# A change to a kernel

A Trainium2 kernel in raw Bass. Each change is traced through the code before it is run; then its result is given, and at the end why.

## The inputs

From the reference program:

~~~python
D_MODEL = 1024
BATCH = 1
SEQ = 256
DEPTH = 2
N_EVEN = (DEPTH + 1) // 2
N_ODD = DEPTH // 2
MLSTM_HEADS = 4
MLSTM_HEAD_DIM = 128
MLSTM_W = MLSTM_HEADS * MLSTM_HEAD_DIM
MLSTM_CHUNK = 128
CONV_K = 4
NSA_HEADS = 8
NSA_GROUPS = 2
NSA_HPG = NSA_HEADS // NSA_GROUPS
NSA_HEAD_DIM = 64
NSA_W = NSA_HEADS * NSA_HEAD_DIM
NSA_KV_W = NSA_GROUPS * NSA_HEAD_DIM
CMP_LEN = 32
CMP_STRIDE = 16
CMP_HIDDEN = 128
SEL_BLOCK = 64
SEL_TOPK = 16
WINDOW = 512
Q_BLOCK = 128
ROPE_THETA = 500000.0
ROPE_DIM = NSA_HEAD_DIM // 4
EVEN_MIX_W = MLSTM_W + NSA_W
MLSTM_SPLITS = (MLSTM_W,) * 5 + (MLSTM_HEADS, MLSTM_HEADS)
NSA_SPLITS = (NSA_W,) + (NSA_KV_W,) * 6 + (3 * NSA_HEADS, NSA_W)
MLSTM_COLS = sum(MLSTM_SPLITS)
NSA_COLS = sum(NSA_SPLITS)
EVEN_IN_COLS = MLSTM_COLS + NSA_COLS
HGRN_HEADS = 8
HGRN_HEAD_DIM = 128
HGRN_W = HGRN_HEADS * HGRN_HEAD_DIM
HGRN_CHUNK = 64
ODD_IN_COLS = 4 * HGRN_W
EPS = 1e-6
NEG = -1e30
DEPTH_2 = 1
N_META = 16
BLOCK = 128
HEAD_DIM = 64
D_FF = 2816
def setup_inputs(seed=0):
    out = dict(first_inputs(seed))
    for name, value in second_inputs(seed + 1).items():
        if name != "x":
            out[name + "_2"] = value
    return out
def setup_inputs(seed=0):
    import zlib
    import numpy as np
    out = dict(_drawn_inputs(seed))
    spreads = {}
    factors = {'mlstm_conv_b': 8.0,
     'mlstm_head_norm': 8.0,
     'nsa_q_norm': 8.0,
     'nsa_k_norm': 8.0,
     'cmp_k_pos': 8.0,
     'cmp_v_pos': 3.322,
     'hgrn_head_norm': 4.989,
     'ffn1_norm_2': 7.26,
     'mix_norm_2': 4.452,
     'rwkv_w_up_2': 4.806,
     'rwkv_k_k_2': 200.0,
     'rwkv_k_a_2': 3.846,
     'rwkv_lnx_w_2': 195.586,
     'rwkv_lnx_b_2': 194.794,
     'ffn2_norm_2': 27.916,
     'final_norm_2': 22.902}
    for name, (base, spread) in spreads.items():
        noise = np.random.default_rng([zlib.crc32(name.encode()), seed]).standard_normal(out[name].shape)
        drawn = base * np.exp(spread * noise) if base else spread * noise
        out[name] = __import__('jax').numpy.asarray(drawn.astype(out[name].dtype))
    for name, factor in factors.items():
        out[name] = (out[name] * factor).astype(out[name].dtype)
    return out
~~~

## The kernel

This version passes the check below. Parts that the changes do not touch are left out, as marked.

~~~python
from contextlib import ExitStack
import numpy as np
import concourse.bass as bass
from concourse import mybir
F32 = mybir.dt.float32
F32R = mybir.dt.float32r
BF16 = mybir.dt.bfloat16
U32 = mybir.dt.uint32
ALU = mybir.AluOpType
ACT = mybir.ActivationFunctionType
AX = mybir.AxisListType
P = 128
D = 1024
KT = D // P
T = 256
TM = 16
TT = T + TM
# ... lines 18 to 68 left out
G_P = G_F1 + GU_UNITS + KT
# ... lines 70 to 73 left out
MM_BANKS = 4
# ... lines 75 to 81 left out
    at, out = 0, {}
# ... lines 83 to 86 left out
VEC, NVEC = _offsets([
    ("norm0", 8), ("norm1", 8), ("ffn1", 8), ("mix", 8), ("ffn2", 8), ("final", 8),
# ... lines 89 to 100 left out
def constants():
# ... lines 102 to 113 left out
    def rope(pos):
        half = 8
        inv = (500000.0 ** (-np.arange(half, dtype=np.float32) / np.float32(half))).astype(np.float32)
# ... lines 117 to 158 left out
def pack(i):
# ... lines 160 to 175 left out
    at = [0]
# ... lines 177 to 200 left out
    for half in EO_HALVES:
        for m in range(0, KT, 2):
            for i in range(2):
                stream[at[0]].reshape(P, KT, P)[:, 4 * i:4 * i + 4, :] = w_out[list(half), :, m + i, :].transpose(1, 0, 2)
# ... lines 205 to 211 left out
    for j in range(P_UNITS):
        if P_RWKV[j] is None:
            kind, m = P_STICK[j]
            at0 = 512 * "qkv".index(kind) + m * P
            unit(w_in[:, at0:at0 + P])
        elif P_RWKV[j] < 12:
# ... lines 218 to 221 left out
    for half in PO_HALVES:
        for m in range(0, KT, 2):
            for i in range(2):
                stream[at[0]].reshape(P, KT, P)[:, 4 * i:4 * i + 4, :] = w_out[list(half), :, m + i, :].transpose(1, 0, 2)
# ... lines 226 to 232 left out
    col("norm0", f["norm_w"][0])
    col("norm1", f["norm_w"][1])
    for name, key in (("ffn1", "ffn1_norm_2"), ("mix", "mix_norm_2"), ("ffn2", "ffn2_norm_2"), ("final", "final_norm_2"),
# ... lines 236 to 278 left out
        "log1p", "nqk_sq", "hx_sq", "hx_th", "hx_f", "kc_sq", "gates_th", "nz_th", "kc_rs", "cmp_e", "qk_th",
        "mh_sq", "oz_th", "mh_rs", "lb_th", "f_th", "f_log", "q_th", "z_th", "hg_sq", "hg_sq2", "hg_rs", "hg_rs2",
        "lora_th", "g_th", "decay_th", "a_th", "kk_sq", "kk_rs", "e_c", "e_cx", "e_nc", ),
    "VectorE": (
        "logf", "hx_arg", "gelu_ready", "kc_n", "kc_ready", "cmp_sub", "cmp_p", "lb_arg", "f_read",
        "q_ready", "kk_raw", "kk_n2", "cum", "cum_x", "bonus_in", "g_in", "bonus_out"),
}
def groups_at(b):
    return (0, 1, 2) if b < TM else (0, 1)
def level_count(li, g):
    return sum(len(groups_at(b)) for b in RW_LEVELS[:li]) + g + 1
def last_level(g):
# ... lines 291 to 297 stand in the diff
    if G_E <= g < G_E + E_UNITS:
        return even_unit(g - G_E) + 1
    for g0, u0 in ((G_EO, U_EO), (G_PO, U_PO)):
        if g0 <= g < g0 + KT:
            return u0 + 4 + (g - g0) // 2 + 1
    for g0, u0, n in ((G_H, U_H, H_UNITS), (G_HO, U_HO, KT),
                      (G_F1, U_F1, GU_UNITS), (G_P, U_P, P_UNITS), (G_F2, U_F2, GU_UNITS)):
        if g0 <= g < g0 + n:
            return u0 + (g - g0) + 1
    g0, u0 = (G_F1, U_F1) if g < G_P else (G_F2, U_F2)
    m = g - g0 - GU_UNITS
    return u0 + GU_UNITS + (FT * (m + 1) - 1) // KT + 1
def program(nc, stream, vec_d, row_d, mat_d, cst_d, x_d, out_d):
    with ExitStack() as ctx:
        def sb(name, shape, dt=F32, at=ctx):
            return at.enter_context(nc.sbuf_tensor(name, shape, dt))
        sems = {}
        def S(name):
            for engine, names in ONCE.items():
                if name in names:
                    name = engine + "_once"
            if name not in sems:
                sems[name] = ctx.enter_context(nc.semaphore(name))
            return sems[name]
        def once(name):
            for names in ONCE.values():
                if name in names:
                    return S(name), names.index(name) + 1
# ... lines 326 to 330 left out
        xT = sb("xT", [P, KT, TT])
# ... lines 332 to 337 left out
        sq = sb("sq", [P, KT, TT])
# ... lines 339 to 347 left out
        ps = ctx.enter_context(nc.psum_tensor("ps", [P, 8, 512], F32))
# ... lines 349 to 359 left out
        flat_sq = sq[:].rearrange("p a b -> p (a b)")[:, 0:8 * T]
# ... lines 361 to 394 left out
        early.close()
        hA = sb("hA", [P, 8, 2, P], at=hg)
        fK = sb("fK", [P, 8, T], at=hg)
        fQ = sb("fQ", [P, 8, T], at=hg)
        fZ = mixT[:, :, TM:TT]
        fC = flat_sq
        ivt = sb("ivt", [P, 2, D], at=hg)
        dif = sb("dif", [P, 2, 8 * T], at=hg)
        qkl = sb("qkl", [P, 2, 8 * T], at=hg)
        lbs = sb("lbs", [P, 6, 8], at=hg)
        hX = sb("hX", [P, 8, P], at=hg)
# ... lines 406 to 412 stand in the diff
        fhalf = sb("fhalf", [P, TT], at=ff)
        ff.close()
        mx = ExitStack()
        pr = sb("pr", [P, 14, 1 + TT], at=mx)
        pA = sb("pA", [P, 4, TT], at=mx)
        pK = sb("pK", [P, 4, TT], at=mx)
        pT = sb("pT", [P, 4, TT], at=mx)
        yT = sb("yT", [P, 4, TT], at=mx)
        eL = sb("eL", [P, 4, 5], at=mx)
        state = sb("state", [P, 2, 4, 64], at=mx)
        AR = hT[:].rearrange("p (m w) t -> p m w t", w=2)
        BK = sq[:].rearrange("p (m w) t -> p m w t", w=2)
# ... lines 425 to 440 left out
        rN = sb("rN", [P, 2, 17, 64], at=rw)
        rX = sb("rX", [P, 17, 64], at=rw)
        rWA = sb("rWA", [P, 17, P], at=rw)
        rUM = rWA
        tokv = sb("tokv", [P, 17, 64], at=rw)
        tokb = rN[:].rearrange("p w q t -> p (w q t)")[:, 0:2048].rearrange("p (w g) -> p w g", w=2)
        phi = sb("phi", [P, 3, 4, 64], at=rw)
        rR = rN0[:].rearrange("p q t -> p (q t)").rearrange("p (j t) -> p j t", j=4)
        rw.close()
        tail = pT[:].rearrange("p a b -> p (a b)")
        tailA = tail[:, 0:128].rearrange("p (w t) -> p w t", w=2)
# ... lines 452 to 457 stand in the diff
            return vec[:, VEC[name] + i:VEC[name] + i + 1]
        def C(name, n=P, rows=P):
            at = CST[name]
            return cst[0:rows, at:at + n] if at < CST1 else cst1[0:rows, at - CST1:at - CST1 + n]
        def mid(ap, n):
            return ap.unsqueeze(1).broadcast_to([ap.shape[0], n, ap.shape[-1]])
        def end(ap, n):
            return ap.unsqueeze(2).broadcast_to([ap.shape[0], ap.shape[1], n])
        def in_order(eng, own):
            n = {}
            def step(ins, sem=own):
                key = next((e for e, names in ONCE.items() if sem in names), sem)
                n[key] = n.get(key, 0) + 1
                assert key == sem or once(sem)[1] == n[key], sem
                ins.then_inc(S(sem), 1)
                eng.wait_ge(S(sem), n[key])
# ... lines 474 to 476 left out
        def _(sp):
            for k in range(0, KT, 2):
                sp.dma_start(xT[:, k:k + 2, :], x_d[:, k:k + 2, :]).then_inc(S(f"x_in{k // 2}"), 16)
# ... lines 480 to 488 left out
            with sp.Fori(1, rounds) as it:
                for s in range(SLOTS):
                    sp.wait_ge(S("w_split"), it * SLOTS + (s + 1 - SLOTS))
                    sp.dma_start(ring[:, s, :], stream[it * SLOTS + s]).then_inc(S(f"w_ready{s}"), 16)
# ... lines 493 to 495 left out
            for k in range(0, KT, 2):
                sp.wait_ge(S("norm_h"), (len(NORMS) - 1) * KT + k + 2)
# ... lines 498 to 500 left out
        def _(pool):
            def low(s, u):
                pool.wait_ge(S("w_high"), u + 1)
                nc.gpsimd.tensor_tensor(wlo[:, s, :], ring[:, s, :], whi[:, s, :].bitcast(F32),
                                        ALU.subtract).then_inc(S("w_split"), 1)
            def lows(u0, u1):
                r0, r1 = -(-u0 // SLOTS), u1 // SLOTS
                for u in range(u0, r0 * SLOTS):
                    low(u % SLOTS, u)
                if r1 > r0:
                    with pool.Fori(r0, r1) as it:
                        for s in range(SLOTS):
                            low(s, it * SLOTS + s)
                for u in range(r1 * SLOTS, u1):
                    low(u % SLOTS, u)
            def decays(lev):
# ... lines 517 to 522 left out
                if lev < 8:
                    nc.gpsimd.tensor_tensor(d, cv, cv[:, :, b - 1:b].broadcast_to([P, n, 2 * b]), ALU.subtract).then_inc(S("lev_d"), 1)
                else:
                    nc.gpsimd.tensor_tensor(d[:, :, 0:b], cv[:, :, 0:b], cv[:, :, b - 1:b].broadcast_to([P, n, b]),
                                            ALU.subtract).then_inc(S("lev_d"), 1)
# ... lines 528 to 557 left out
        def _(pe):
# ... lines 559 to 567 left out
            def bank(g):
                if g >= MM_BANKS:
                    who = OWNER[g - MM_BANKS]
                    pe.wait_ge(S("drained_" + who), drained(who, g - MM_BANKS))
                return g % MM_BANKS
# ... lines 573 to 579 left out
            def feature_pair(u, g, t0, ready, tag=None):
                xh, xl = acts(tag)
# ... lines 582 to 604 left out
            def norm(tag, n):
                i = NORMS.index(tag)
                if i == 0:
                    pe.wait_ge(S("early_in"), 32)
                elif tag not in LATE:
                    filler(1)
                pe.wait_ge(S("norm_sum"), sums_up_to(tag))
                m = mm(ps[:, 7, 0:n], C("ones"), sq[:, 0, 0:n], True, SUMMED[tag] == KT)
                for k in range(SUMMED[tag], KT):
                    pe.wait_ge(S("norm_sq"), KT * i + k + 1)
                    m = mm(ps[:, 7, 0:n], C("ones"), sq[:, k, 0:n], False, k == KT - 1)
                m.then_inc(S("norm_ss"), 1)
                if tag in ("norm1", "mix"):
                    filler(3)
            def even_in():
                ready = ("norm_h", 0)
# ... lines 621 to 624 left out
                for j in range(2, E_UNITS):
                    if j in E_PAIRS:
                        token_pair(even_unit(j), G_E + j, ready)
                    elif j - 1 not in E_PAIRS:
# ... lines 629 to 671 left out
            def compress():
                pe.wait_ge(S("xc_ready"), 10)
                for kind in range(2):
                    for half in range(2):
                        wh, wl = weights(U_C + 2 * kind + half)
                        for j in range(8):
                            at = 8 * half + j
# ... lines 679 to 733 left out
            def mlstm_back(h):
                pe.wait_ge(S("mlstm_st"), h + 1)
                if h == 0:
                    pe.wait_ge(S("att_o"), 8)
                    pe.wait_ge(S("drained_v"), drained("v", G_E + E_V + 3))
# ... lines 739 to 815 left out
            def project(u0, g0, nth, t0):
                feature_pair(u0, g0, t0, ("mix_split", nth * KT))
                for m in range(2, KT):
                    feature_tile(u0 + m, g0 + m, t0, ("mix_split", nth * KT))
            def project_halves():
                for h, half in enumerate(EO_HALVES):
                    for m in range(4):
                        wh, wl = weights(U_EO + 4 * h + m)
                        b = bank(G_EO + m) if h == 0 else (G_EO + m) % MM_BANKS
                        for i in range(2):
                            for n, k in enumerate(half):
# ... lines 827 to 832 left out
            def hgrn_in():
                ready = ("norm_h", KT)
                feature_pair(U_H, G_H, TM, ready)
                for j in range(2, H_UNITS):
                    if H_OWNER[j] == "a":
                        feature_tile(U_H + j, G_H + j, TM, ready)
                    elif (j - H_IV) % 2 == 0:
                        token_pair(U_H + j, G_H + j, ready)
            def hgrn():
                for lev in range(9):
                    q = qkl[:, lev % 2, :].rearrange("p (h t w) -> p h t w", h=8, t=2)
                    pe.wait_ge(S("lev_qk"), 2 * lev + 2)
                    if lev < 8:
                        b0 = 4 * ((lev + 1) % 2)
                        if lev == 1:
                            pe.wait_ge(S("drained_a"), drained("a", G_HO - 1))
                            pe.wait_ge(S("drained_v"), drained("v", G_HO - 1))
# ... lines 850 to 880 left out
                m.then_inc(S("hg_ss2"), 1)
            def ffn(tag, u0, g0, first, c0):
                d0 = drained("v", g0 - 1)
                xh, xl = acts(tag)
                def gate_up(it, f4):
                    for j in range(2 * f4, 2 * f4 + 2):
                        pe.wait_ge(S("w_split"), it * 8 + (u0 + j + 1))
                        pe.wait_ge(S("drained_v"), it * 8 + (d0 + j - 3))
                        s = (u0 + j) % SLOTS
                        for k in range(KT):
                            at = slice(k * P, (k + 1) * P)
# ... lines 892 to 897 stand in the diff
                    gate_up(0, f4)
                with pe.Fori(1, FT // 4) as it:
                    for f4 in range(4):
                        gate_up(it, f4)
                for f4 in range(FT % 4):
                    gate_up(FT // 4, f4)
                for m in range(KT):
                    b = bank(g0 + GU_UNITS + m)
                    for k in range(FT):
                        n = m * FT + k
                        u = u0 + GU_UNITS + n // KT
# ... lines 909 to 915 stand in the diff
                            last.then_inc(S("w_used"), 1)
            def mixed(h, m):
                wh, wl = weights(U_PO + 4 * h + m)
                b = (G_PO + m) % MM_BANKS
                for i in range(2):
                    for n, k in enumerate(PO_HALVES[h]):
                        pe.wait_ge(S("mix_split"), 2 * KT + 4 * h + n + 1)
                        last = mm3(ps[:, b, i * T:(i + 1) * T], wh[:, 4 * i + n, :], wl[:, 4 * i + n, :],
                                   aH[:, k, TM:TT], aL[:, k, TM:TT], h == 0 and i == 0 and n == 0, h == 1 and n == 3)
                last.then_inc(S("w_used"), 1)
            def mixer_in():
                between = {3: decay_rates, 5: learning_rates, 8: key_lengths}
                feature_pair(U_P, G_P, 0, ("norm_h", 3 * KT))
                for j in range(2, P_UNITS):
                    feature_tile(U_P + j, G_P + j, 0, ("norm_h", 3 * KT))
# ... lines 931 to 999 left out
            def rwkv():
# ... lines 1001 to 1022 left out
                pe.wait_ge(S("drained_v"), drained("v", G_P + P_UNITS - 1))
# ... lines 1024 to 1193 left out
            norm("norm0", T)
            even_in()
            project_halves()
            norm("norm1", T)
            hgrn_in()
            hgrn()
            project(U_HO, G_HO, 1, TM)
            ffn("ffn1", U_F1, G_F1, 0, 0)
            norm("mix", TT)
            mixer_in()
            rwkv()
            ffn("ffn2", U_F2, G_F2, FT, TM)
            norm("final", T)
        @block.scalar
        def _(act):
            step, act_n = in_order(act, "act_step")
            def func(out, in_, f, sem="act_step", **kw):
# ... lines 1211 to 1221 stand in the diff
                func(rstd[:, 0:n], rstd[:, 0:n], ACT.Exp, "norm_rstd", scale=-0.5)
                if tag == "norm0":
                    high(1)
                if tag in ("norm0", "norm1", "mix"):
                    for k in range(KT):
                        act.wait_ge(S("norm_x"), ("norm0", "norm1", "mix").index(tag) * KT + k + 1)
                        func(aH[:, k, TT - n:TT], hT[:, k, TT - n:TT], ACT.Copy, "norm_hi")
            def mix_high(ready, seen, tiles, c0):
                for i, k in enumerate(tiles):
                    act.wait_ge(S(ready), seen + i + 1)
                    func(aH[:, k, c0:TT], mixT[:, k, c0:TT], ACT.Copy, "mix_hi")
            def norm0():
                nc.scalar.preload_act_table_set(LOG_EXP)
                for k in range(KT):
                    act.wait_ge(S(f"x_in{k // 2}"), 16)
                    square("norm0", k, TM, T)
                high(0)
                act.wait_ge(S("setup"), 5)
                norm("norm0", T)
                for u in range(2, SLOTS):
                    high(u)
            def squares_behind(tag, u0, n_units, g0, c0, n):
                nc.scalar.preload_act_table_set(LOG_EXP)
                k = 0
                for u in range(u0, u0 + n_units):
                    while k < KT and used_by(g0 + k) <= u + 1:
                        square(tag, k, c0, n)
# ... lines 1249 to 1251 left out
                if tag in LATE:
                    ahead(u0 + n_units - 1)
                norm(tag, n)
                if tag not in LATE:
                    ahead(u0 + n_units - 1)
            def ahead(u, it=0):
# ... lines 1258 to 1260 left out
                act.wait_ge(S("w_used"), it * 8 + (u + 1))
                high(v, it)
            def high(v, it=0):
                act.wait_ge(S(f"w_ready{v % SLOTS}"), it * (8 // SLOTS * 16) + 16 * (v // SLOTS + 1))
# ... lines 1265 to 1268 left out
            before_norm = {"norm1": ("drained_v", drained("v", G_EO - 1)), "ffn1": ("drained_v", drained("v", G_HO - 1)),
                           "mix": ("drained_v", drained("v", G_F1 + GU_UNITS - 1)), "ffn2": ("drained_v", drained("v", G_PO - 1)),
                           "final": ("drained_v", drained("v", G_F2 + GU_UNITS - 1))}
            def drain(g, out, width=T, bias=None, rows=P):
                act.wait_ge(S("w_used"), used_by(g))
                kw = {"bias": bias} if bias is not None else {}
                func(out, ps[0:rows, g % MM_BANKS, 0:width], ACT.Identity, "drained_a", **kw)
            def even_in():
# ... lines 1277 to 1285 left out
                for j in range(E_UNITS):
                    if E_QK <= j < E_QK + 8:
                        convolved(j)
                    elif E_OWNER[j] == "a":
                        drain(G_E + j, dst[j], bias=V("ev_b", j))
# ... lines 1291 to 1302 left out
                    if j == 25:
                        act.wait_ge(S("drained_v"), drained("v", G_E + E_QK + 7))
# ... lines 1305 to 1325 left out
            def convolved(j):
                g, m = G_E + j, j - E_QK
                now = ps[:, g % MM_BANKS, 0:T]
                act.wait_ge(S("w_used"), used_by(g))
                func(now, now, ACT.Identity, bias=V("ev_b", j))
                func(qk[:, m, :], now, ACT.Identity, "conv_start", scale=V("conv_w", 4 * m + 3), bias=V("conv_b", m))
            def masks():
# ... lines 1333 to 1336 left out
                func(later_bf[:], C("nge"), ACT.Identity, "masks", scale=-BIG, bias=eps[:, 4:5])
            def queries_sq():
                func(rs[:], nqk[:], ACT.Square, "nqk_sq")
# ... lines 1340 to 1344 left out
            def hidden():
                ahead_of(U_C, C_UNITS)
                func(hx[:, 1, :], ps[0:2 * NCMP, 6, 0:2 * P], ACT.Square)
                func(hx[:, 1, :], hx[:, 1, :], ACT.Identity, "hx_sq", scale=0.044715, bias=eps[0:2 * NCMP, 2:3])
# ... lines 1349 to 1353 left out
            def second_layer():
# ... lines 1355 to 1357 left out
                func(kct[:, 1, :], kct[:, 0, :], ACT.Square, "kc_sq")
# ... lines 1359 to 1372 left out
            def mlstm(m):
# ... lines 1374 to 1386 left out
                else:
                    act.wait_ge(S("mlstm_h"), 4)
                    func(rs[:, 0:4, :], hm[:], ACT.Square, "mh_sq")
# ... lines 1390 to 1405 left out
            def hgrn_in():
                act.wait_ge(*once("lb_arg"))
                func(lbs[:, 0, :], lbs[:, 0, :], ACT.Tanh, "lb_th", scale=0.5)
                for j in range(H_UNITS):
                    if H_OWNER[j] == "a":
                        dst, bias, m = ((fF, "fp_b", j), (fQ, "qp_b", j - H_Q), (fZ, "z_b", j - H_Z0 - (8 if j > H_Z0 else 0)))[min(j // 8, 2)]
                        drain(G_H + j, dst[:, m, :], bias=V(bias, m))
# ... lines 1413 to 1421 left out
                        if j == H_UNITS - 2:
                            powers((0,))
            def powers(levels):
                for lev in levels:
                    b = (LEVELS + (P,))[lev]
                    act.wait_ge(S("lev_d"), lev + (1 if lev < 7 else 2))
                    d = dif[:, lev % 2, :].rearrange("p (n w) -> p n w", w=2 * b)
                    func(d[:, :, 0:b], d[:, :, 0:b], ACT.Exp, "lev_e", scale=-1.0)
                    func(d[:, :, b:], d[:, :, b:], ACT.Exp, "lev_e")
            def hgrn():
                powers(range(1, 8))
# ... lines 1433 to 1438 stand in the diff
                         ("hg_sq", "hg_sq2")[i])
                for i in range(2):
                    act.wait_ge(*once(("hg_ss", "hg_ss2")[i]))
                    r = dif[:, 1, i * 1024:(i + 1) * 1024]
                    func(r, ps[:, 2 * i:2 * i + 2, :].rearrange("p a b -> p (a b)"), ACT.Ln, scale=1.0 / P, bias=eps[:, 0:1])
                    func(r, r, ACT.Exp, ("hg_rs", "hg_rs2")[i], scale=-0.5)
                mix_high("mix_x", KT, range(KT), TM)
            def ffn(u0, g0, first, c0):
                d0 = drained("v", g0 - 1)
                def gate(it, f4):
                    ahead(u0 + 2 * f4, it)
                    act.wait_ge(S("ffn_gate"), it * 4 + (first + f4 + 1))
                    act.wait_ge(S("drained_v"), it * 8 + (d0 + 2 * f4 + 1 - 8))
                    nc.scalar.activation(fth[:, f4, c0:TT], ps[:, (g0 + 2 * f4) % MM_BANKS, 0:TT - c0], ACT.Tanh,
                                         scale=0.5).then_inc(S("ffn_th"), 1)
                    ahead(u0 + 2 * f4 + 1, it)
                with act.Fori(0, FT // 4) as it:
                    for f4 in range(4):
                        gate(it, f4)
                for f4 in range(FT % 4):
                    gate(FT // 4, f4)
                act.wait_ge(S("ffn_th"), first + FT)
            def mixer_in():
                def lora():
                    act.wait_ge(S("drained_v"), drained("v", G_P + 1))
                    func(pr[0:32, 12, 1:1 + TT], pr[0:32, 12, 1:1 + TT], ACT.Tanh, "lora_th")
                    func(pr[:, 13, 1:1 + TT], pr[:, 13, 1:1 + TT], ACT.Tanh, "g_th", scale=0.5)
                def decay_rates():
                    act.wait_ge(*once("lora_w"))
                    for j in range(4):
                        func(pD[:, j, :], ps[:, 4 + j, 0:TT], ACT.Tanh, "decay_th" if j == 3 else "act_step", scale=0.5, bias=V("w0", j))
                def learning_rates():
                    act.wait_ge(*once("lora_a"))
                    for j in range(4):
                        func(pA[:, j, :], ps[:, 4 + j, 0:TT], ACT.Tanh, "a_th" if j == 3 else "act_step", scale=0.5, bias=V("a0", j))
                def key_squares():
                    nc.scalar.preload_act_table_set(LOG_EXP)
                    act.wait_ge(*once("kk_raw"))
                    func(pT[:], pK[:], ACT.Square, "kk_sq")
# ... lines 1478 to 1493 left out
                for j in range(P_UNITS):
                    act.wait_ge(S("w_used"), used_by(G_P + j))
                    now = ps[:, (G_P + j) % MM_BANKS, 0:TT]
# ... lines 1497 to 1499 left out
                    else:
                        if n_shift == 0:
                            act.wait_ge(S("sb_pad"), 3)
                        if n_shift >= 4:
                            before = [g for g in range(j) if P_RWKV[g] is not None][n_shift - 4]
                            act.wait_ge(S("drained_v"), drained("v", G_P + before))
                        func(pS[:, n_shift % 4, 1:1 + TT], now, ACT.Identity, "shift", scale=V("mu", P_RWKV[j]))
# ... lines 1507 to 1530 left out
            def rwkv():
# ... lines 1532 to 1567 left out
                for j in range(4):
                    act.wait_ge(S("gn_d"), j + 1)
                    func(pT[:, j, TM:TT], yT[:, j, TM:TT], ACT.Square, "gn_sq")
# ... lines 1571 to 1578 left out
            norm0()
            even_in()
            memory_out()
            squares_behind("norm1", U_EO + 2, KT - 2, G_EO, TM, T)
            hgrn_in()
            hgrn()
            squares_behind("ffn1", U_HO, KT, G_HO, 0, TT)
            ffn(U_F1, G_F1, 0, 0)
            squares_behind("mix", U_F1 + GU_UNITS, DN_UNITS, G_F1 + GU_UNITS, 0, TT)
            mixer_in()
            rwkv()
            squares_behind("ffn2", U_PO + 1, KT - 1, G_PO, TM, T)
            ffn(U_F2, G_F2, FT, TM)
            squares_behind("final", U_F2 + GU_UNITS, DN_UNITS, G_F2 + GU_UNITS, TM, T)
        @block.vector
        def _(dve):
            step, dve_n = in_order(dve, "dve_step")
            def tt(out, a, b, op, sem="dve_step"):
                step(nc.vector.tensor_tensor(out, a, b, op), sem)
            def ts(out, a, s1, s2, op0, op1=None, sem="dve_step"):
                if op1 is None:
                    step(nc.vector.tensor_scalar(out, a, s1, s2, op0), sem)
                else:
                    step(nc.vector.tensor_scalar(out, a, s1, s2, op0, op1), sem)
            def stt(out, a, s, b, op0, op1, sem="dve_step"):
# ... lines 1604 to 1610 stand in the diff
            def norm(tag, c0, n, w):
                i = NORMS.index(tag) * KT
                first = tag == "norm0"
                if first:
                    for k in range(1, SUMMED[tag]):
                        add_square(tag, k, n)
                    dve.wait_ge(S("early_in"), 32)
                    scaled_vectors()
                    low(0)
                dve.wait_ge(S("norm_rstd"), NORMS.index(tag) + 1)
                split = tag != "final"
                lag = 1 if first else 2
                for j in range(KT + lag):
                    if j < KT:
                        nc.vector.scalar_tensor_tensor(out=hT[:, j, c0:c0 + n], in0=xT[:, j, c0:c0 + n], scalar=V(w, j),
                                                       in1=rstd[:, 0:n], op0=ALU.mult, op1=ALU.mult)\
                            .then_inc(S("norm_x" if split else "norm_h"), 1)
                    if first and j == 1:
                        low(1)
                    if split and j >= lag:
                        k = j - lag
                        dve.wait_ge(S("norm_hi"), i + k + 1)
# ... lines 1633 to 1638 stand in the diff
            def mix_split(k, c0):
                step(nc.vector.tensor_copy(aH[:, k, c0:TT], mixT[:, k, c0:TT]))
                tt(aL[:, k, c0:TT], mixT[:, k, c0:TT], aH[:, k, c0:TT].bitcast(F32), ALU.subtract, "mix_split")
            def setup():
                for j, v in enumerate((EPS, LNX_EPS, 1.0, 10 * float(np.log(2.0)), -BIG)):
                    step(nc.vector.memset(eps[:, j:j + 1], v), "setup")
            def scaled_vectors():
                for name, n, f in (("w0", 8, 0.5), ("mnorm", 4, 0.25), ("hnorm", 8, 0.5), ("nqk", 4, 0.125)):
                    ts(vec[:, VEC[name]:VEC[name] + n], vec[:, VEC[name]:VEC[name] + n], f, None, ALU.mult, sem="setup")
                ts(vec[:, VEC["nmu"]:VEC["nmu"] + 14], vec[:, VEC["mu"]:VEC["mu"] + 14], -1.0, 1.0, ALU.mult, ALU.add, sem="setup")
            def drain_pair(g, outs, off):
                dve.wait_ge(S("w_used"), used_by(g + 1))
                for j, out in enumerate(outs):
                    src = ps[:, (g + 1) % MM_BANKS, :].rearrange("p (t u n) -> p t u n", t=2, u=2)[:, :, j, :]
                    tt(out, src, mid(row[:, off + j * P:off + (j + 1) * P], 2), ALU.add, "drained_v")
            def convolved(j):
                g, m = G_E + j, j - E_QK
                dve.wait_ge(S("conv_start"), m + 1)
                for tap in range(3):
                    lag = 3 - tap
                    stt(qk[:, m, lag:T], ps[:, g % MM_BANKS, 0:T - lag], V("conv_w", 4 * m + tap), qk[:, m, lag:T], ALU.mult, ALU.add,
                        "drained_v" if tap == 2 else "dve_step")
            def even_in():
                between = {4: (small_columns,), 5: (forget,), 6: (gate_columns,), 8: (gate_maxima, compress), 10: (normalized, hidden),
                           11: (rotated,), 15: (kc_n, gated), 16: (kc_rot,), 18: (compressed,)}
                for j in range(E_UNITS):
# ... lines 1665 to 1675 left out
                    if j == 27:
                        dve.wait_ge(*once("qk_th"))
                        for m in range(2):
                            stt(qk[:, 4 * m:4 * m + 4, :], th[:, 4 * m:4 * m + 4, :], 1.0, qk[:, 4 * m:4 * m + 4, :], ALU.add, ALU.mult, "qk_ready")
                    if j in ML_AT:
                        mlstm(ML_AT[j])
                    if j == 32:
                        for n in range(4):
                            at = mixT[:, 4 + n, TM:TT]
                            dve.wait_ge(S("mix_hi"), n + 1)
                            tt(fxL[:, 4 + n, TM:TT], at, fxH[:, 4 + n, TM:TT].bitcast(F32), ALU.subtract, "mix_split")
                dve.sem_inc(S("mix_x"), 4)
                dve_n["mix_x"] = 4
                dve.wait_ge(*once("mh_sq"))
                dve.wait_ge(*once("oz_th"))
                stt(hm[:], th[:, 0:4, :], 1.0, hm[:], ALU.add, ALU.mult)
                stt(oz[:, 4:8, :], th[:, 4:8, :], 1.0, oz[:, 4:8, :], ALU.add, ALU.mult)
# ... lines 1693 to 1695 left out
                for h in range(5):
                    if h < 4:
                        stt(now(h), hm[:, h, :], V("mnorm", h), now(h), ALU.mult, ALU.mult, "mix_x")
                    if h >= 1:
                        dve.wait_ge(S("mix_hi"), h + 4)
                        tt(fxL[:, h - 1, TM:TT], now(h - 1), fxH[:, h - 1, TM:TT].bitcast(F32), ALU.subtract, "mix_split")
# ... lines 1702 to 1706 left out
            def forget():
                dve.wait_ge(*once("log1p"))
                stt(gl[:, 3, :], gl[:, 0, :], 0.0, ps[:, 7, 64:72], ALU.min, ALU.subtract, "logf")
            def gate_columns():
                dve.wait_ge(*once("bcum"))
                step(nc.vector.tensor_copy(gl[:, 4, :], ps[:, 4, 0:8]), "gate_cols")
                tt(gl[:, 5, :].rearrange("p (a b) -> p a b", a=2), small[:, :, 0:4], ps[:, 4, 0:8].rearrange("p (a b) -> p a b", a=2),
                   ALU.subtract, "gate_cols")
# ... lines 1715 to 1719 left out
            def normalized():
                for j in range(6):
                    dve.wait_ge(S("nqk_rs"), j // 2 + 1)
                    r = ps[:, (4, 5, 7)[j // 2], (j % 2) * T:(j % 2 + 1) * T]
                    stt(nqk[:, j, :], nqk[:, j, :], V("nqk", j), r, ALU.mult, ALU.mult, "nqk_n")
# ... lines 1725 to 1732 left out
            def gated():
                dve.wait_ge(*once("nz_th"))
                stt(nz[:], th[:, 0:4, :], 1.0, nz[:], ALU.add, ALU.mult)
            def kc_n():
                dve.wait_ge(*once("kc_rs"))
                stt(kct[:, 2, :], kct[:, 0, :], V("kcn"), ps[:, 6, 256:256 + NCMP], ALU.mult, ALU.mult, "kc_n")
# ... lines 1739 to 1744 left out
            def compress():
# ... lines 1746 to 1756 left out
                tt(xcL[:], xc[:], xcH[:].bitcast(F32), ALU.subtract, "xc_ready")
            def hidden():
# ... lines 1759 to 1762 left out
                stt(hx[:, 0, :], hx[:, 2, :], 1.0, x, ALU.add, ALU.mult, "gelu_ready")
            def mlstm(m):
# ... lines 1765 to 1770 left out
                if m < 4:
                    dve.wait_ge(S("mlstm_e"), m + 1)
                    stt(mST[:, m % 2, :], ps[:, 6, 0:384], 0.25 * P ** -0.5, mE[:, m % 2, :], ALU.mult, ALU.mult, "mlstm_st")
            def gate3():
                return small[:, :, 8:32].rearrange("p t (h b) -> p t h b", b=3)
            def compressed():
# ... lines 1777 to 1782 left out
                tt(pc[:], pc[:], end(cs[:, 0, :], NCMP), ALU.subtract, "cmp_sub")
# ... lines 1784 to 1794 left out
            def attend(p):
# ... lines 1796 to 1801 left out
                if p >= 1:
                    qo, io = (p - 1) // 4, (p - 1) % 4
                    dve.wait_ge(S("att_av"), p)
                    stt(mixT[:, 4 + io, TM + qo * P:TM + (qo + 1) * P], ps[:, 7, 0:P], 0.5, nz[:, io, qo * P:(qo + 1) * P],
                        ALU.mult, ALU.mult, "att_o")
                if p < 8:
                    dve.wait_ge(S("att_exp"), 4 * p + 4)
                    r = pst[:, p % 2, 1, :]
                    step(nc.vector.reciprocal(r, r))
                    r2 = r.rearrange("p (g k) -> p g k", g=2)
                    tt(r2, r2, gate3()[:, qt, i:8:4, 1:3], ALU.mult)
                    tt(diag[:, p % 2, :].rearrange("p (n q) -> p n q", n=4), mid(C("ident"), 4), end(r, P), ALU.mult, "att_p")
            def residual(tag, g0, c0, scale=1.0):
                wide = TT if tag in ("ffn1", "mix") else T
                for m in range(KT + 1):
                    if m < KT:
                        dve.wait_ge(S("w_used"), used_by(g0 + m))
                        out = ps[:, (g0 + m // 2) % MM_BANKS, (m % 2) * T:(m % 2 + 1) * T] if tag in ("norm1", "ffn2") else \
# ... lines 1820 to 1836 stand in the diff
                tt(lb(0), l0, l1, ALU.subtract, "lb_arg")
                dve.wait_ge(*once("lb_th"))
                ts(lb(1), lb(0), -0.25, 0.25, ALU.mult, ALU.add)
                ts(lb(2), lb(1), -1.0, 1.0, ALU.mult, ALU.add)
                ts(lb(3), lb(1), 0.5, None, ALU.mult)
                ts(lb(4), lb(1), -0.5, None, ALU.mult)
                step(nc.vector.memset(dif[:, 0, :], 1.0))
                step(nc.vector.memset(dif[:, 0, :].rearrange("p (n w) -> p n w", w=P)[:, :, 0:1], 0.0))
                dve.wait_ge(*once("f_th"))
                t8 = dif[:, 1, :].rearrange("p (a b) -> p a b", a=8)
                for h in range(8):
                    ts(fF[:, h, :], t8[:, h, :], lbs[:, 1, h:h + 1], lbs[:, 2, h:h + 1], ALU.mult, ALU.add, "f_ready")
# ... lines 1849 to 1855 left out
                stt(fQ[:], t8, 1.0, fQ[:], ALU.add, ALU.mult, "q_ready")
                dve.sem_inc(S("lev_qk"), 2)
                dve_n["lev_qk"] = 2
                for j in range(0, 8, 2):
                    drain_pair(G_H + H_IV + j, [ivt[:, :, (j + i) * P:(j + i + 1) * P] for i in range(2)], ROW["iv"] + j * P)
            def hgrn():
# ... lines 1862 to 1878 left out
                    flat = lambda t: view(t[:].rearrange("p a b -> p (a b)"))
                    dve.wait_ge(S("lev_e"), 2 * lev)
                    if lev >= 3:
                        dve.wait_ge(S("lev_s"), 4 * (lev - 1))
                    tt(o[:, :, 0:b], d[:, :, 0:b], flat(fK)[:, :, 0:b], ALU.mult, "lev_qk")
                    tt(o[:, :, b:], d[:, :, b:], flat(fQ)[:, :, b:], ALU.mult, "lev_qk")
                for lev in range(1, 9):
                    products(lev)
                    banks_of(lev - 1)
                for j in range(2):
                    dve.wait_ge(S("lev_s"), 4 * 8 + j + 1)
# ... lines 1890 to 1895 stand in the diff
                        dve.wait_ge(*once(("hg_rs", "hg_rs2")[h // 4]))
                        half = slice(h * T, (h + 4) * T)
                        tt(dif[:, 1, half], dif[:, 1, half], ps[:, 4 + h // 2:6 + h // 2, :].rearrange("p a b -> p (a b)"), ALU.mult)
                    if h < KT:
                        stt(mixT[:, h, TM:TT], dif[:, 1, at], V("hnorm", h), fZ[:, h, :], ALU.mult, ALU.mult, "mix_x")
                    if h >= 1:
                        mix_low(KT + h, h - 1, TM)
# ... lines 1903 to 1909 stand in the diff
                    dve.wait_ge(S("ffn_th"), it * 4 + (first + f4 + 1))
                    dve.wait_ge(S("drained_v"), it * 8 + (d0 + 2 * f4))
                    nc.vector.scalar_tensor_tensor(out=half, in0=fth[:, f4, c0:TT], scalar=1.0,
                                                   in1=gate, op0=ALU.add,
# ... lines 1914 to 1927 stand in the diff
                for f4 in range(FT % 4):
                    pair(FT // 4, f4, FT - FT % 4 + f4)
                dve.wait_ge(S("drained_v"), d0 + GU_UNITS)
                dve_n["drained_v"] += GU_UNITS
                residual("mix" if first == 0 else "final", g0 + GU_UNITS, c0, 0.25)
            def mixer_in():
                k = pr[:, 4:8, 1:1 + TT]
                flat = lambda t: t[:].rearrange("p a b -> p (a b)")
                def raw_keys():
                    for j in range(4):
                        ts(pK[:, j, :], k[:, j, :], V("k_k", j), None, ALU.mult, sem="kk_raw" if j == 3 else "dve_step")
# ... lines 1939 to 1947 left out
                def keys():
                    dve.wait_ge(*once("kk_rs"))
                    tt(pK[:], pK[:], pT[:], ALU.mult)
                    for j in range(4):
                        ts(pT[:, j, :], pA[:, j, :], 1.0, V("k_a", j), ALU.subtract, ALU.mult)
                def scaled_keys():
                    stt(k, pT[:], 1.0, k, ALU.add, ALU.mult)
# ... lines 1955 to 1959 left out
                def exclusive():
                    tt(pD[:], pC[:], pD[:], ALU.subtract, "cum_x")
# ... lines 1962 to 1965 left out
                def alpha():
                    dve.wait_ge(*once("e_cx"))
                    stt(AR[:, :, 0, :], pK[:], -1.0, pD[:], ALU.mult, ALU.mult)
# ... lines 1969 to 1983 left out
                for j in range(P_UNITS):
                    i = P_RWKV[j]
                    if i is not None:
                        dve.wait_ge(S("shift"), n_shift + 1)
                        stt(pr[:, i, 1:1 + TT], ps[:, (G_P + j) % MM_BANKS, 0:TT], V("nmu", i), pS[:, n_shift % 4, 0:TT],
                            ALU.mult, ALU.add, "drained_v")
# ... lines 1990 to 1992 left out
                    if j in P_Z:
# ... lines 1994 to 1997 left out
                        stt(zp[:], ps[:, 4:6, 0:432], 0.0, zl[:], ALU.max, ALU.add, "sb_sp")
            def rwkv():
                def late(li):
                    if li < 4:
# ... lines 2002 to 2005 left out
                        ts(now, pr[:, li, 1 + TM:1 + TT], V("r_k", li), None, ALU.mult)
# ... lines 2007 to 2011 left out
                first = C("rlevt", 64).bitcast(U32)
# ... lines 2013 to 2016 left out
                step(nc.vector.copy_predicated(rGI[:, 0, 16, :], first, ps[:, 4, 0:64]))
                tt(rA[:, 16, :], ps[:, 4, 64:256], C("rwtail", 192), ALU.mult, "r_mask")
                for i, (q0, b) in enumerate(((0, 0), (4, 2), (8, 4), (12, 0))):
                    dve.wait_ge(S("r_mats"), i + 2)
                    src = ps[:, b:b + 2, :].rearrange("p b (j w) -> p (b j) w", w=256)
                    step(nc.vector.copy_predicated(rGI[:, 0, q0:q0 + 4, :], mid(first, 4), src[:, :, 0:64]))
# ... lines 2023 to 2069 left out
                for j in range(4):
                    dve.wait_ge(S("gn_mean"), 2 * (j // 2) + 2)
                    stt(yT[:, j, TM:TT], two(4, j), -1.0 / 64, yT[:, j, TM:TT], ALU.mult, ALU.add, "gn_d")
                dve.wait_ge(S("gn_sq"), 4)
                dve.wait_ge(*once("g_out"))
                for j in range(4):
                    stt(yT[:, j, TM:TT], yT[:, j, TM:TT], V("lnx_w", j), two(6, j), ALU.mult, ALU.mult)
                    stt(pK[:, j, TM:TT], pK[:, j, TM:TT], V("lnx_b", j), two(6, j), ALU.add, ALU.mult)
# ... lines 2078 to 2085 left out
            norm("norm0", TM, T, "norm0")
            even_in()
            residual("norm1", G_EO, TM)
            norm("norm1", TM, T, "norm1")
            hgrn_in()
            hgrn()
            residual("ffn1", G_HO, TM)
            ffn(U_F1, G_F1, 0, 0)
            norm("mix", 0, TT, "mix")
            mixer_in()
            rwkv()
            residual("ffn2", G_PO, TM)
            ffn(U_F2, G_F2, FT, TM)
            norm("final", TM, T, "final")
# ... lines 2100 to 2112 left out
~~~

## The check

Each version is built for the chip and then run in the instruction-level simulator with its race detector on. The run must end, and the outputs must be finite and agree with the reference within bounds. A version can fail by a data race, a semaphore race, a deadlock, NaN or inf, wrong values, a read of memory that it has not written, or a refusal by the build. The simulator fills memory that was never written with NaN and refuses most reads of bytes that still belong to an earlier tile.

## Change 1, to the kernel above

~~~diff
--- before.py
+++ after.py
@@ -291,7 +291,7 @@
     return max(li for li, b in enumerate(RW_LEVELS) if g in groups_at(b))
 NORMS = ("norm0", "norm1", "ffn1", "mix", "ffn2", "final")
 LATE = ("ffn1", "ffn2")
-SUMMED = {"norm0": 7, "norm1": 5, "ffn1": 7, "mix": 5, "ffn2": 5, "final": 5}
+SUMMED = {"norm0": 7, "norm1": 5, "ffn1": 7, "mix": 5, "ffn2": 7, "final": 5}
 def sums_up_to(tag):
     return sum(SUMMED[n] - 1 for n in NORMS[:NORMS.index(tag) + 1])
 def used_by(g):
@@ -406,7 +406,6 @@
         hg.close()
         b1.close()
         ff = ExitStack()
-        fact = sb("fact", [P, 2, TT], at=ff)
         fH = sb("fH", [P, FT, TT], F32R, at=ff)
         fL = sb("fL", [P, FT, TT], F32R, at=ff)
         fth = sb("fth", [P, 4, TT], at=ff)
@@ -452,6 +451,10 @@
         tailB = tail[:, 128:256].rearrange("p (w t) -> p w t", w=2)
         tailV = tail[:, 256:320]
         mx.close()
+        def late_tile(m):
+            return ps[:, 4 + m % 2, 0:T]
+        def sq_sum(tag, n):
+            return ps[:, 6 if tag in LATE else 5, 0:n]
         def acts(tag):
             return (fxH[:], fxL[:]) if tag in ("ffn1", "ffn2") else (aH[:], aL[:])
         def V(name, i=0):
@@ -892,6 +895,8 @@
                             m = mm3(ps[:, (g0 + j) % MM_BANKS, 0:TT - c0], whi[:, s, at], wlo[:, s, at], xh[:, k, c0:TT], xl[:, k, c0:TT],
                                     k == 0, k == KT - 1)
                         m.then_inc(S("w_used"), 1)
+                if tag == "ffn1":
+                    pe.wait_ge(S("meta_lo"), KT)
                 feature_pair(u0, g0, c0, ("norm_h", NORMS.index(tag) * KT), tag)
                 norm(tag, TT - c0)
                 for f4 in range(1, 4):
@@ -909,7 +914,7 @@
                         if n % KT == 0:
                             wh, wl = weights(u)
                         if m == 0:
-                            pe.wait_ge(S("ffn_split"), first + k + 1)
+                            pe.wait_ge(S("drained_v"), d0 + 2 * k + 2)
                         last = mm3(ps[:, b, 0:TT - c0], wh[:, n % KT, :], wl[:, n % KT, :], fH[:, k, c0:TT], fL[:, k, c0:TT],
                                    k == 0, k == FT - 1)
                         if n % KT == KT - 1:
@@ -1211,11 +1216,15 @@
                 step(nc.scalar.activation(out, in_, f, **kw), sem)
             LOG_EXP = "natural_log_exp_and_others"
             def square(tag, k, c0, n):
-                if tag != "norm0":
+                if tag in LATE:
+                    act.wait_ge(S("resid_x"), LATE.index(tag) * KT + k + 1)
+                    func(acts(tag)[0][:, k, TM:TT], late_tile(k), ACT.Identity, "norm_hi", scale=V(tag, k))
+                elif tag != "norm0":
                     act.wait_ge(S(before_norm[tag][0]), before_norm[tag][1] + k + 1)
-                if tag in LATE:
-                    func(acts(tag)[0][:, k, c0:TT], xT[:, k, c0:TT], ACT.Identity, "norm_hi", scale=V(tag, k))
-                func(sq[:, k, 0:n], xT[:, k, c0:c0 + n], ACT.Square, "norm_sq")
+                func(sq_sum(tag, n) if k == 0 and tag != "norm0" else sq[:, k, 0:n], xT[:, k, c0:c0 + n], ACT.Square, "norm_sq")
+            def meta_high():
+                for k in range(KT):
+                    func(acts("ffn1")[0][:, k, 0:TM], xT[:, k, 0:TM], ACT.Identity, "meta_hi", scale=V("ffn1", k))
             def norm(tag, n):
                 act.wait_ge(S("norm_ss"), NORMS.index(tag) + 1)
                 func(rstd[:, 0:n], ps[:, 7, 0:n], ACT.Ln, scale=1.0 / D, bias=eps[:, 0:1])
@@ -1433,6 +1442,7 @@
                 act.wait_ge(S("lev_s"), 4 * 8)
                 func(qkl[:, 1, :].rearrange("p (a b) -> p a b", a=8), fZ, ACT.Tanh, "z_th", scale=0.5)
                 nc.scalar.preload_act_table_set(LOG_EXP)
+                meta_high()
                 for i in range(2):
                     act.wait_ge(*once(("hg_o", "hg_o2")[i]))
                     func(dif[:, 0, i * 1024:(i + 1) * 1024], ps[:, 4 + 2 * i:6 + 2 * i, :].rearrange("p a b -> p (a b)"), ACT.Square,
@@ -1604,7 +1614,8 @@
                 step(nc.vector.scalar_tensor_tensor(out=out, in0=a, scalar=s, in1=b, op0=op0, op1=op1), sem)
             def add_square(tag, k, n):
                 dve.wait_ge(S("norm_sq"), NORMS.index(tag) * KT + k + 1)
-                tt(sq[:, 0, 0:n], sq[:, 0, 0:n], sq[:, k, 0:n], ALU.add, "norm_sum")
+                so_far = sq[:, 0, 0:n] if tag == "norm0" else sq_sum(tag, n)
+                tt(sq[:, 0, 0:n] if k == SUMMED[tag] - 1 else so_far, so_far, sq[:, k, 0:n], ALU.add, "norm_sum")
             def low(u):
                 dve.wait_ge(S("w_high"), u + 1)
                 tt(wlo[:, u, :], ring[:, u, :], whi[:, u, :].bitcast(F32), ALU.subtract, "w_split")
@@ -1633,6 +1644,8 @@
                         nc.vector.tensor_tensor(aL[:, k, c0:c0 + n], hT[:, k, c0:c0 + n], aH[:, k, c0:c0 + n].bitcast(F32),
                                                 ALU.subtract).then_inc(S("norm_h"), 1)
                 dve.wait_ge(S("norm_h"), i + KT)
+                dve_n["norm_h"] = i + KT
+                dve_n["norm_h"] = i + KT
             def mix_low(n, k, c0):
                 dve.wait_ge(S("mix_hi"), n)
                 tt(aL[:, k, c0:TT], mixT[:, k, c0:TT], aH[:, k, c0:TT].bitcast(F32), ALU.subtract, "mix_split")
@@ -1820,17 +1833,26 @@
                             ps[:, (g0 + m) % MM_BANKS, 0:TT - c0]
                         if tag in ("mix", "final"):
                             tt(out, out, rstd[:, 0:TT - c0], ALU.mult)
-                        stt(xT[:, m, c0:TT], out, scale, xT[:, m, c0:TT], ALU.mult, ALU.add, "drained_v")
+                        if tag in LATE:
+                            stt(late_tile(m), out, scale, xT[:, m, c0:TT], ALU.mult, ALU.add, "drained_v")
+                            step(nc.vector.tensor_copy(xT[:, m, c0:TT], late_tile(m)), "resid_x")
+                        else:
+                            stt(xT[:, m, c0:TT], out, scale, xT[:, m, c0:TT], ALU.mult, ALU.add, "drained_v")
                     if tag in LATE and m >= 1:
-                        low_half(tag, m - 1, wide)
+                        low_half(tag, m - 1)
                     if 2 <= m <= SUMMED[tag]:
                         add_square(tag, m - 1, wide)
                 if tag in LATE:
                     dve.wait_ge(S("norm_rstd"), NORMS.index(tag) + 1)
-            def low_half(tag, k, n):
-                high, low = [t[:, k, TT - n:TT] for t in acts(tag)]
+            def low_half(tag, k):
+                high, low = [t[:, k, TM:TT] for t in acts(tag)]
                 dve.wait_ge(S("norm_hi"), NORMS.index(tag) * KT + k + 1)
-                stt(low, xT[:, k, TT - n:TT], V(tag, k), high.bitcast(F32), ALU.mult, ALU.subtract, "norm_h")
+                stt(low, late_tile(k), V(tag, k), high.bitcast(F32), ALU.mult, ALU.subtract, "norm_h")
+            def meta_low():
+                for k in range(KT):
+                    high, low = [t[:, k, 0:TM] for t in acts("ffn1")]
+                    dve.wait_ge(S("meta_hi"), k + 1)
+                    stt(low, xT[:, k, 0:TM], V("ffn1", k), high.bitcast(F32), ALU.mult, ALU.subtract, "meta_lo")
             def hgrn_in():
                 lb = lambda j: lbs[:, j, :]
                 l0, l1 = vec[:, VEC["lb0"]:VEC["lb0"] + 8], vec[:, VEC["lb1"]:VEC["lb1"] + 8]
@@ -1890,6 +1912,7 @@
                     step(nc.vector.tensor_copy(hX[:, 4 * j:4 * j + 4, :], ps[:, 4 + j, :].rearrange("p (h w) -> p h w", h=4)), "lev_a")
                 dve.wait_ge(*once("z_th"))
                 stt(fZ, qkl[:, 1, :].rearrange("p (a b) -> p a b", a=8), 1.0, fZ, ALU.add, ALU.mult)
+                meta_low()
                 for h in range(KT + 1):
                     at = slice(h * T, (h + 1) * T)
                     if h in (0, 4):
@@ -1903,7 +1926,7 @@
             def ffn(u0, g0, first, c0):
                 d0 = drained("v", g0 - 1)
                 def pair(it, f4, f):
-                    half, prod = fhalf[:, c0:TT], fact[:, f4 % 2, c0:TT]
+                    half, prod = fhalf[:, c0:TT], ps[:, (g0 + 2 * f4 + 1) % MM_BANKS, 0:TT - c0]
                     gate = ps[:, (g0 + 2 * f4) % MM_BANKS, 0:TT - c0]
                     dve.wait_ge(S("w_used"), it * 8 + (u0 + 2 * f4 + 1))
                     nc.vector.tensor_tensor(gate, gate, rstd[:, 0:TT - c0], ALU.mult).then_inc(S("ffn_gate"), 1)
@@ -1914,14 +1937,13 @@
                                                    op1=ALU.mult).then_inc(S("drained_v"), 1)
                     dve.wait_ge(S("drained_v"), it * 8 + (d0 + 2 * f4 + 1))
                     dve.wait_ge(S("w_used"), it * 8 + (u0 + 2 * f4 + 2))
-                    nc.vector.tensor_tensor(prod, half, ps[:, (g0 + 2 * f4 + 1) % MM_BANKS, 0:TT - c0],
-                                            ALU.mult).then_inc(S("drained_v"), 1)
-                    dve.wait_ge(S("drained_v"), it * 8 + (d0 + 2 * f4 + 2))
+                    nc.vector.tensor_tensor(prod, half, prod, ALU.mult).then_inc(S("ffn_act"), 1)
+                    dve.wait_ge(S("ffn_act"), it * 4 + (first + f4 + 1))
                     nc.vector.tensor_copy(fH[:, f, c0:TT], prod).then_inc(S("ffn_hi"), 1)
                     dve.wait_ge(S("ffn_hi"), it * 4 + (first + f4 + 1))
                     nc.vector.tensor_tensor(fL[:, f, c0:TT], prod, fH[:, f, c0:TT].bitcast(F32),
-                                            ALU.subtract).then_inc(S("ffn_split"), 1)
-                    dve.wait_ge(S("ffn_split"), it * 4 + (first + f4 + 1))
+                                            ALU.subtract).then_inc(S("drained_v"), 1)
+                    dve.wait_ge(S("drained_v"), it * 8 + (d0 + 2 * f4 + 2))
                 with dve.Fori(0, FT // 4) as it:
                     for f4 in range(4):
                         pair(it, f4, it * 4 + f4)
~~~

### Trace

1. Hunks in order.
 - `SUMMED["ffn2"]` goes from 5 to 7.
 - `fact` (2·272·4 = 2176 bytes a partition) is removed, so `fH`, `fL`, `fth` and `fhalf` move down.
 - `late_tile(m)` names PSUM bank 4+m%2. `sq_sum` names bank 6 for `LATE` tags, bank 5 otherwise.
 - PE waits `meta_lo` ≥ 8 before ffn1. Its down projection waits `drained_v` instead of `ffn_split`.
 - ACT `square` waits `resid_x` for `LATE`, reads `late_tile`, and puts square 0 in PSUM. `meta_high` is new.
 - `add_square` accumulates in PSUM and ends in `sq[:, 0]`.
 - `dve_n["norm_h"]` is set, twice.
 - `residual`, `low_half` and `pair` are reworked, and `meta_low` is new. `prod` becomes a PSUM bank, and `ffn_act` is new.

2. `SUMMED`. For ffn2, `2 <= m <= 7` calls `add_square` for k = 1..6, six increments. `sums_up_to` counts `SUMMED[n] - 1` = 6. PE then multiplies `sq[:, 0]` and the one remaining tile k = 7. Every consumer printed derives from the table, so the counts agree.

3. Moving `fH`. Does its first tile now cover bytes an hgrn or mixer buffer still uses? `fH[:, 0]` is first written after `w_used`, `ffn_gate` and `ffn_th` of ffn1, which follow PE's `norm_h` waits and so DVE's whole hgrn work. In the other direction, `pr` (14·273·4 = 15288 bytes) starts the next scope. It already overlapped `fH` beyond 2176 bytes, so its first writes already had to follow PE's last `fH` reads. The pad writers are in left-out lines. Space only shrinks.

4. `pair`, with real numbers. For f = 0, `half` brings `drained_v` to d0+1. `prod` is bank (g0+1)%4, written by `tensor_tensor(prod, half, prod, ALU.mult)`: one PSUM input, fp32 output. `ffn_act` ≥ first+1 is awaited, then `fH`, then `fL` raises `drained_v` to d0+2.
 PE reuses that bank at j = 5, waiting d0+j-3 = d0+2, so it starts after `fL` has read `prod`. For j = 4 it waits d0+1, after `half` has read the gate. In the loop, it = 1, f4 = 0 waits d0+9, exactly 8 later.
 FT = 2816/128 = 22: five rounds of four plus f = 20, 21, ending at d0+44 = d0+`GU_UNITS`. `dve_n` gains the same 44.
 `half` is overwritten only after `ffn_act`, hence after `prod` read it. Closed.

5. PE's `pe.wait_ge(S("drained_v"), d0 + 2 * k + 2)`: k = 0 needs d0+2, k = 10 needs d0+22, k = 21 needs d0+44. Each is reached by that pair's `fL`, which itself waited on `ffn_hi`. Both `fH` and `fL` are covered. ACT's wait of d0+2·f4+1-8 still names `half` of four pairs before, the last reader of that `fth` slot.

6. `late_tile` reuse. Iteration m = 0 writes bank 4, copies to `xT`, and raises `resid_x` to 1. ACT reads bank 4 into `fxH` and then squares `xT`. Iteration 1 writes bank 5, then `low_half(tag, 0)` waits `norm_hi` and reads bank 4. Iteration 2 rewrites bank 4 after both readers. Could ACT and DVE meet in one bank? DVE's copy completes before `resid_x`, and DVE returns to that bank only after `norm_hi`, so no. The last, m = 8, runs only `low_half(7)` on bank 5.
 `resid_x` runs 1..8 for ffn1 and 9..16 for ffn2, as `LATE.index(tag) * KT + k + 1` asks.

7. Deadlock between the two? ACT's square k waits `resid_x` k+1. DVE reaches it after `norm_hi` for k-2 and, at most, `norm_sq` for k-2, both issued earlier on ACT. In ffn2 the extra add at m = 7 needs square 6, whose `resid_x` came at m = 6. No cycle.

8. Does anything still rely on `drained_v` meaning that `xT` is updated? For `LATE`, `square` now waits `resid_x`. `drained_v` frees PE's source bank, and the `stt` that raises it has read that bank. The `before_norm` entries for ffn1 and ffn2 simply go unused.

9. `sq_sum`. ACT writes square 0 into bank 5 or 6, at most 272 fp32 = 1088 bytes, inside 2048. DVE's first add waits `norm_sq` for k = 1, so square 0 is done as well. The in-place adds have one PSUM and one SBUF input. k = `SUMMED`-1 writes `sq[:, 0]`, which PE reads after `norm_sum`. For norm0, the old buffer stays.
 Other users of these banks: before ffn1, DVE reads banks 4–7 in hgrn ahead of `residual`, and ACT's squares of them precede `hg_rs`, which DVE awaited. In ffn, PE uses 0–3 plus 7 for `norm`. The projections use `% MM_BANKS`.
 `filler(1)` precedes the sum in norm1, mix and final, and its bank is in left-out lines. The Trainium skill's PSUM page says two engines on one bank and quadrant at once raise a collision. No printed line puts filler in bank 5, and `LATE` norms, where bank 6 is used, skip filler.

10. `norm_h`. After norm1, i+KT = 16, so ffn1's low halves count 17..24 and PE waits 16+k+1. After mix it is 32; ffn2 gives 33..40 and final reaches 48. The second assignment repeats the same value. The own-engine wait is now exact.

11. Meta columns. `xT[:, k, 0:TM]` comes from `x_in`, and the norm1 and ffn1 residuals write only from c0 = 16, so the early values are final. `meta_high` raises `meta_hi` 1..8; `meta_low` waits k+1 and raises `meta_lo` to 8. PE waits 8, which also covers the high half through DVE's wait. ACT waits for nothing inside `meta_high`, so no cycle appears. In the printed even part `fxH`/`fxL` are written only in TM:TT. Their allocation is left out, but they are used both before hgrn and in ffn, and no printed line aliases them.

12. Operands. ACT writing fp32 to PSUM, and DVE reading one PSUM tensor, are what the PSUM page of the Trainium skill allows. `V("ffn1", k)` belongs to the vectors already used as the scale. Three net semaphores are added; the total cannot be formed.

13. Nothing printed fails. The riskiest new access is the in-PSUM `prod`, closed by moving the second `drained_v` increment onto `fL`. `late_tile` reuse is closed by `low_half`'s `norm_hi` wait. The residual doubt is filler's unseen bank and `fxH`'s unseen allocation. The forecast is a pass.

Verdict before the run: it passes the check (chance of passing: 82 in 100).

### Result

The version passed the check. It also gave the right result on a Trainium2 chip.

## Why change 1 passed

A near version failed with a data race:

~~~text
RaceCondition: Single-core race (core 0)
WRITE(ps) without proper synchronization with prior op READ(ps) which is DVE instruction #332, but this WRITE is only synchronized with DVE instructions through #331.
Prior Instruction I-11099 : DVE TensorScalarPtr wait:S[norm_hi]>=17 out=[dt.float32r@fxL_set+16:[[2176, 128], [1, 256]]] in=[dt.float32@ps_set+2048:[[4096, 128], [1, 256]], dt.float32@vec_set+16:[[270, 128], [1, 1]], dt.float32@fxH_set+16:[[2176, 128], [1, 256]]] op0=AluOpType.mult reverse0=False op1=AluOpType.subtract reverse1=False apply_transpose=False is_tensor_scalar_addr=False is_scalar_tensor_tensor=True is_tensor_tensor_scan=False negate_second_output=False  update:S[norm_h]++1
[cut]
~~~

From that version to this one:

~~~diff
--- before.py
+++ after.py
@@ -1645,4 +1645,6 @@
                                                 ALU.subtract).then_inc(S("norm_h"), 1)
                 dve.wait_ge(S("norm_h"), i + KT)
+                dve_n["norm_h"] = i + KT
+                dve_n["norm_h"] = i + KT
             def mix_low(n, k, c0):
                 dve.wait_ge(S("mix_hi"), n)
~~~

The tightest place is the reuse of `late_tile`, which alternates between PSUM banks 4 and 5. At m = 1 `low_half(tag, 0)` reads bank 4 on DVE. At m = 2 the residual's `stt(late_tile(m), ...)` writes bank 4 again on the same engine.

The wait between them is the one `step` issues after the low half: `eng.wait_ge(S(sem), n[key])` on `norm_h`. `norm` increments `norm_h` with plain `.then_inc`, which `n` does not count. `dve_n["norm_h"] = i + KT` corrects this: it stands at 16 after norm1, so ffn1's low halves wait for 17..24. It is 32 after mix, and ffn2's wait for 33..40.

The near version lacks those lines. Its count starts at 0, so ffn1's waits of 1..8 are already met by 16. Its message names DVE #332, which waits `norm_hi` >= 17 and reads `ps_set+2048` (bank 4) into `fxL`. The later WRITE is synchronized only through #331. The writer is not named; likely it is the m = 2 `stt`.

Before the change the low half read `xT[:, k, ...]`, which the later iterations printed do not rewrite, so the stale count did no harm there. The rule, that DVE program order alone does not order this write behind that read, comes from the message. The second, identical assignment is inert.

The trace in hindsight. The forecast was right. Step 10 found the deciding line: "The own-engine wait is now exact", 17..24 for ffn1. It did not tie that to bank reuse.

Step 13 is false: "`late_tile` reuse is closed by `low_half`'s `norm_hi` wait". That wait comes before the low half's read and covers only ACT's read; the low half's own read is closed by `norm_h` >= 17. Step 6's "after both readers" is true, but it names no other wait for the rewrite.

Step 11, "ACT waits for nothing inside `meta_high`", is false: `step` waits on `meta_hi`, 1 to 8. These are its own increments, so no cycle.

Steps 3, 9 and 11 leaned on left-out lines (pad writers, `filler`'s bank, `fxH`'s allocation); the pass settles them for the checker.

To carry over. When a change moves an operand into an alternating PSUM buffer, check that the same-engine wait after its last reader names a count above what the semaphore already holds, especially where other code increments that semaphore outside the counting helper.
